# A change to a kernel

A Trainium2 kernel in Tile for eight cores. Each change is traced through the code before it is run; then its result is given, and at the end why.

## The inputs

From the reference program:

~~~python
D_MODEL = 1024
BATCH = 1
SEQ = 512
DEPTH = 2
GRID_W = 64
Q_BLOCK = 128
HEAD_DIM = 64
EPS = 1e-6
A_HEADS = 8
A_KV_HEADS = 2
A_GROUP = A_HEADS // A_KV_HEADS
A_WIDTH = A_HEADS * HEAD_DIM
A_KV_WIDTH = A_KV_HEADS * HEAD_DIM
ROPE_THETA = 10000.0
B_WIDTH = D_MODEL // 2
B_GROUPS = 8
CONV_WIDTH = 31
EVEN_IN = A_WIDTH + 2 * A_KV_WIDTH + 2 * B_WIDTH
EVEN_MIX = A_WIDTH + B_WIDTH
C_HEADS = 8
C_HEAD_DIM = D_MODEL // (2 * C_HEADS)
C_WIDTH = 2 * C_HEADS * C_HEAD_DIM
ODD_IN = 3 * C_WIDTH
REL_BUCKETS = 32
REL_MAX_DIST = 128
MOE_GROUPS = 4
MOE_PER_GROUP = 8
MOE_EXPERTS = MOE_GROUPS * MOE_PER_GROUP
MOE_TOPK = 2
MOE_HIDDEN = 512
MOE_BLOCK = 128
N_EVEN = (DEPTH + 1) // 2
N_ODD = DEPTH // 2
kernel_name = 'hybrid_gqa_conformer_diffattn_hmoe_encoder'
~~~

The reference program's inputs, by name, type and shape, before any split over the cores:

~~~text
x: bfloat16 [1, 512, 1024]
norm_mix: bfloat16 [2, 1024]
norm_ffn: bfloat16 [2, 1024]
norm_final: bfloat16 [1024]
ev_w_in: bfloat16 [1, 1024, 1792]
ev_q_norm: bfloat16 [1, 64]
ev_k_norm: bfloat16 [1, 64]
ev_conv_w: bfloat16 [1, 31, 512]
ev_conv_b: bfloat16 [1, 512]
ev_gn_g: bfloat16 [1, 512]
ev_gn_b: bfloat16 [1, 512]
ev_w_out: bfloat16 [1, 1024, 1024]
od_w_in: bfloat16 [1, 1024, 3072]
od_lam_q1: bfloat16 [1, 64]
od_lam_k1: bfloat16 [1, 64]
od_lam_q2: bfloat16 [1, 64]
od_lam_k2: bfloat16 [1, 64]
od_subln: bfloat16 [1, 128]
od_w_out: bfloat16 [1, 1024, 1024]
rel_bias: bfloat16 [32, 8]
moe_w_group: bfloat16 [2, 1024, 4]
moe_b_group: bfloat16 [2, 4]
moe_w_expert: bfloat16 [2, 1024, 32]
moe_b_expert: bfloat16 [2, 32]
moe_w1: bfloat16 [2, 32, 1024, 512]
moe_w3: bfloat16 [2, 32, 1024, 512]
moe_w2: bfloat16 [2, 32, 512, 1024]
~~~

## The kernel

This version passes the check below. Parts that the changes do not touch are left out, as marked.

~~~python
import math
import numpy as np
import concourse.bass as bass
from concourse import mybir
F32 = mybir.dt.float32
BF = mybir.dt.bfloat16
I32 = mybir.dt.int32
ALU = mybir.AluOpType
ACT = mybir.ActivationFunctionType
AX = mybir.AxisListType
ET = mybir.EngineType
GROUPS = [list(range(8))]
# ... lines 13 to 65 left out
def kernel(tc, ins, outs):
    import ml_dtypes
    nc = tc.nc
    ins = {k: v[tuple(slice(None) for _ in v.shape)] for k, v in ins.items()}
    pin = [False]
# ... lines 71 to 83 left out
    V, S, T, P, D = (Ordered(e) for e in (nc.vector, nc.scalar, nc.tensor, nc.gpsimd, nc.sync))
# ... lines 85 to 94 left out
    with contextlib.ExitStack() as es:
        cpool = es.enter_context(tc.tile_pool(name="consts", bufs=1))
        wpool = es.enter_context(tc.tile_pool(name="weights", bufs=1))
        sp = es.enter_context(tc.tile_pool(name="work", bufs=1))
        sm = es.enter_context(tc.tile_pool(name="small", bufs=1))
        s2p = es.enter_context(tc.tile_pool(name="mid", bufs=2))
        psp = es.enter_context(tc.psum_pool(name="ps", bufs=8))
        def ps(dt=F32):
            return psp.tile([128, 512 if dt == F32 else 1024], dt, tag="ps", name="ps")
        pin[0] = True
        rowa = cpool.tile([8, 128], BF, name="rowa")
        P.dma_start(out=rowa[:], in_=ins["norm_mix"][0:1].rearrange("l (k p) -> (l k) p", p=128))
        rowq = sp.tile([1, 128], BF, name="rowq")
        P.dma_start(out=rowq[:, 0:64], in_=ins["ev_q_norm"])
        P.dma_start(out=rowq[:, 64:128], in_=ins["ev_k_norm"])
        cB = cpool.tile([128, 896], BF, name="cB")
        D.dma_start(out=cB[:], in_=cb_d[:, :])
# ... lines 112 to 116 left out
        D.dma_start(out=wz[:, :, 0:64], in_=win[:, :, bass.ds(pid_sp * 64, 64)])
        D.dma_start(out=wz[:, :, 64:128], in_=win[:, :, bass.ds(kvh * 64 + 512, 64)])
# ... lines 119 to 121 left out
        D.dma_start(out=wz[:, :, 128:192], in_=win[:, :, bass.ds(kvh * 64 + 640, 64)])
        rope = sp.tile([128, 2, 4, 64], F32, tag="f1", name="rope")
        D.dma_start(out=rope[:].rearrange("p a c d -> p (a c d)"), in_=rope_d[:, :])
        cF = cpool.tile([128, 536], F32, name="cF")
        D.dma_start(out=cF[:], in_=cf_d[:, :])
        D.dma_start(out=wz[:, :, 192:256], in_=win[:, :, bass.ds(pid_sp * 64 + 768, 64)])
        D.dma_start(out=wz[:, :, 256:320], in_=win[:, :, bass.ds(pid_sp * 64 + 1280, 64)])
        rows = cpool.tile([36, 128], BF, name="rows")
        V.memset(rows[:], 0.0)
        cw2 = cpool.tile([16, 128], BF, name="cw2")
# ... lines 132 to 137 left out
        wrb = sp.tile([128, 2, 8, 36], BF, tag="xb", name="wrb")
        P.dma_start(out=cw2[0:16, 0:64], in_=ins["ev_conv_w"][0, 0:31:2, :])
        P.dma_start(out=cw2[0:15, 64:128], in_=ins["ev_conv_w"][0, 1:31:2, :])
        P.dma_start(out=rows[33:34, 64:128], in_=ins["ev_gn_g"])
        P.dma_start(out=rows[34:35, 64:128], in_=ins["ev_gn_b"])
        P.dma_start(out=rows[35:36, 64:128], in_=ins["ev_conv_b"])
        D.dma_start(out=rows[0:16, :], in_=ins["norm_mix"].rearrange("l (k p) -> (l k) p", p=128))
        D.dma_start(out=rows[16:32, :], in_=ins["norm_ffn"].rearrange("l (k p) -> (l k) p", p=128))
        D.dma_start(out=rows[32:33, :], in_=ins["od_subln"])
        pin[0] = False
        def after(inst, *deps):
            for d in deps:
                tc.add_manual_dep(inst.ins, d.ins.name,
# ... lines 151 to 153 left out
        def load(which, gate=()):
            for f in which:
                inst = f()
                after(inst, *gate)
                if len(chain) >= 2:
                    after(inst, chain[-2])
                chain.append(inst)
# ... lines 161 to 164 left out
        def moe_loads(l, tiles):
            res = []
            for t, n in zip(tiles, ("moe_w1", "moe_w3", "moe_w2")):
                res.append([
                    (lambda t=t, n=n, g=g: D.dma_start(
                        out=t[:, g],
                        in_=ins[n][l, bass.ds(pid_sp + g * 8, 1)].rearrange("o (k p) n -> p (o k) n", p=128)))
                    for g in range(4)])
            return res
        wout = wpool.tile([128, 8, 1024], BF, tag="wout", name="wout")
        wo = ins["ev_w_out"][0].rearrange("(s r p) n -> s p r n", s=2, p=64)
        moe_w = moe_tiles()
        l1_, l3_, l2_ = moe_loads(0, moe_w)
        pin[0] = True
        load([lambda s=s: D.dma_start(out=wout[s * 64:(s + 1) * 64, :, :], in_=wo[s]) for s in range(2)])
        xown = sp.tile([128, 512], BF, name="xown")
        for dh in range(2):
            D.dma_start(out=xown[dh * 64:(dh + 1) * 64, :],
                        in_=x[0, bass.ds(pid_sp * 64, 64), dh * 512:(dh + 1) * 512])
        rb2 = rowp[:, 0:72].rearrange("o (l n) -> o l n", l=2)
        D.dma_start(out=rb2[:, :, 0:4], in_=ins["moe_b_group"].unsqueeze(0))
        D.dma_start(out=rb2[:, :, 4:36], in_=ins["moe_b_expert"].unsqueeze(0))
        load([l1_[0]])
        for l in range(2):
            D.dma_start(out=wrb[:, l, :, 0:4], in_=ins["moe_w_group"][l].rearrange("(k p) n -> p k n", p=128))
            D.dma_start(out=wrb[:, l, :, 4:36], in_=ins["moe_w_expert"][l].rearrange("(k p) n -> p k n", p=128))
        load([l3_[0]])
        D.dma_start(out=ohs[:], in_=oh_d[:, :])
        D.dma_start(out=rbc[:], in_=ins["rel_bias"])
        for i, n in enumerate(("od_lam_q1", "od_lam_k1", "od_lam_q2", "od_lam_k2")):
            D.dma_start(out=lamv[:, i, :], in_=ins[n])
        D.dma_start(out=rown[:], in_=ins["norm_final"].unsqueeze(0))
        load([l1_[1], l3_[1], l1_[2], l3_[2]])
        pin[0] = False
        identB = cB[:, 0:128]
        identF = cF[:, 0:128]
        flip = [0]
        def evac(out, in_, scale=None):
            flip[0] ^= 1
            if flip[0]:
                if scale is None:
                    V.tensor_copy(out, in_)
                else:
                    V.tensor_scalar(out, in_, scale, None, ALU.mult)
            else:
                if scale is None:
                    S.copy(out, in_)
                else:
                    S.activation(out, in_, ACT.Copy, scale=scale)
        def rsq(ap):
            n = ap.free_size()
            mh = cF[:, 528:528 + n]
            if len(ap.shape) == 3:
                mh = mh.rearrange("p (a b) -> p a b", a=ap.shape[1])
            P.tensor_tensor(ap, ap, mh, ALU.pow)
        def rstd_of(xt):
            junk = sm.tile([128, 512], BF, name="junk")
            ss = sm.tile([128, 1], F32, name="ss")
            S.activation(junk[:], xt, ACT.Square, accum_out=ss[:])
            pq = ps()
            T.matmul(pq[:, 0:1], lhsT=cF[:, 128:256], rhs=ss[:], start=True, stop=True)
            r = sm.tile([128, 1], F32, name="rstd")
            V.tensor_scalar(r[:], pq[:, 0:1], 1e-6, None, ALU.add)
            rsq(r[:])
            return r
        def normalise(pn, pes, smes, ch):
# ... lines 231 to 242 stand in the diff
                n = cc.remote_dma_broadcast_einops(dst, src, remote_sem=r, **kw)
                cc.wait_inc(r, 16, acquire=[dst])
        def warm(n):
            pw = ps()
            was, pin[0] = pin[0], True
# ... lines 248 to 270 stand in the diff
            S.copy(xT[:, :, :, 1, :], pxv)
            msg = sp.tile([128, 512], BF, tag="msg", name="msg")
            V.tensor_scalar(msg[:], x1[:], r[:], None, ALU.mult)
            plg = ps()
            for c in range(4):
                for dh in range(2):
                    T.matmul(plg[:, 0:36], lhsT=xT[:, c, dh].rearrange("p q t -> p (q t)"),
                             rhs=wr[:, l, dh * 4 + c, :], start=(c + dh == 0), stop=(c + dh == 4))
            lg = sm.tile([128, 36], F32, name="lg")
            V.scalar_tensor_tensor(lg[:], plg[:, 0:36], r[:], gbc[:, l * 36:l * 36 + 36], ALU.mult, ALU.add)
            gm = sm.tile([128, 1], F32, name="gm")
            V.reduce_max(gm[:], lg[:, 0:4], axis=AX.X)
# ... lines 283 to 285 left out
            V.scalar_tensor_tensor(em[:].rearrange("p (g i) -> p g i", g=4),
                                   oh[:].unsqueeze(2).to_broadcast([128, 4, 8]), 1e30,
                                   lg[:, 4:36].rearrange("p (g i) -> p g i", g=4), ALU.mult, ALU.add)
            m8 = sm.tile([128, 8], F32, name="m8")
            V.max(m8[:], em[:])
            nm = sm.tile([128, 2], F32, name="nm")
            V.tensor_scalar(nm[:, 0:1], m8[:, 0:1], -1.0, None, ALU.mult)
            V.tensor_scalar(nm[:, 1:2], gm[:], -1.0, None, ALU.mult)
            ee = sm.tile([128, 32], F32, name="ee")
            S.activation(ee[:], em[:], ACT.Exp, bias=nm[:, 0:1])
            ge = sm.tile([128, 4], F32, name="ge")
            gs = sm.tile([128, 1], F32, name="gs")
            S.activation(ge[:], lg[:, 0:4], ACT.Exp, bias=nm[:, 1:2], accum_out=gs[:])
            ex = sm.tile([128, 32], F32, name="ex")
            den = sm.tile([128, 1], F32, name="den")
            V.scalar_tensor_tensor(ex[:], em[:], m8[:, 1:2], ee[:], ALU.is_ge, ALU.mult, accum_out=den[:])
# ... lines 302 to 304 left out
            V.reciprocal(rd[:], dg[:])
            gmsg = sm.tile([128, 32], BF, name="gmsg")
            V.tensor_scalar(gmsg[:], ex[:], rd[:], None, ALU.mult)
            ev = sp.tile([128, 8, 512], BF, tag="bigB", name="ev")
            gev = sm.tile([128, 8, 32], BF, name="gev")
            with tc.collective(replica_groups=GROUPS, shared_outs=[ev[:], gev[:]], sems=2) as cc:
                ra, rb = cc.sems
                cc.remote_dma_broadcast_einops(ev[:], msg[:], remote_sem=ra, repeat="R p f -> S p R f")
# ... lines 313 to 318 stand in the diff
            hk = V.tensor_copy(gl[:], gev[:].rearrange("p r (g i) -> p r g i", g=4)[:, :, :, bass.ds(pid_v, 1)]
                          .rearrange("p r g o -> p r (g o)"))
            hook(hk)
            M = sm.tile([128, 9, 4], BF, name="M")
            V.memset(M[:, 8, :], 0.0)
            V.tensor_scalar(M[:, 0:8, :], gl[:], 0.0, None, ALU.is_gt)
            gt = sm.tile([128, 8], BF, name="gt")
            with nc.allow_low_precision(reason="one nonzero term"):
                V.reduce_sum(gt[:], gl[:], axis=AX.X)
            pp = ps()
            pv = pp[:, 0:36].rearrange("p (r e) -> p r e", e=4)
            T.matmul(pv, lhsT=cB[0:64, 512:640], rhs=M[0:64], start=True, stop=False)
            for R in range(8):
                T.matmul(pv[:, R + 1:9, :], lhsT=cB[0:64, 640:768],
                         rhs=M[0:64, R, :].unsqueeze(1).to_broadcast([64, 8 - R, 4]),
                         start=False, stop=(R == 7))
# ... lines 335 to 339 left out
            V.tensor_tensor(t2[:], rk[:, 0:8, :], cF[:, 256:288].rearrange("p (r e) -> p r e", e=4), ALU.add)
            t3 = sm.tile([128, 8, 4], F32, name="t3")
            V.tensor_tensor(t3[:], t1[:], t2[:], ALU.mult)
            slot = sm.tile([128, 8], F32, name="slot")
            V.reduce_sum(slot[:], t3[:], axis=AX.X)
            oneh = sp.tile([128, 8, 256], BF, tag="oneh", name="oneh")
            for R in range(8):
                V.tensor_scalar(oneh[:, R, :], cB[:, 256:512], slot[:, R:R + 1], None, ALU.is_equal)
            nr4 = sm.tile([128, 4, 4], F32, name="nr4")
            V.tensor_tensor(nr4[:], rk[:, 8, :].unsqueeze(2).to_broadcast([128, 4, 4]),
                            cF[:, 352:368].rearrange("p (e k) -> p e k", e=4), ALU.is_gt)
            nr = sm.tile([128, 4], F32, name="nr")
            V.reduce_sum(nr[:], nr4[:], axis=AX.X)
            cum = sm.tile([128, 5], F32, name="cum")
            V.memset(cum[:, 0:1], 0.0)
            for e in range(4):
                V.tensor_tensor(cum[:, e + 1:e + 2], cum[:, e:e + 1], nr[:, e:e + 1], ALU.add)
            bs = sm.tile([128, 4], F32, name="bs")
            V.tensor_scalar(bs[:], cum[:, 0:4], 128.0, -63.0, ALU.mult, ALU.add)
# ... lines 359 to 361 left out
            V.tensor_tensor(o2[:], rk[:, 0:8, :], bs[:].unsqueeze(1).to_broadcast([128, 8, 4]), ALU.add)
            V.tensor_tensor(o2[:], o2[:], o1[:], ALU.mult)
            ovs = sm.tile([128, 8], F32, name="ovs")
            V.reduce_sum(ovs[:], o2[:], axis=AX.X)
            ej = sm.tile([1, 8, 4], F32, name="ej")
            V.tensor_tensor(ej[:], cum[0:1, 1:5].unsqueeze(1).to_broadcast([1, 8, 4]),
                            cF[0:1, 368:400].rearrange("p (j e) -> p j e", e=4), ALU.is_le)
            ejs = sm.tile([1, 9], F32, name="ejs")
            V.reduce_sum(ejs[:, 0:8], ej[:], axis=AX.X)
# ... lines 371 to 373 left out
            def gather(oh_t, n, xg):
                for c in range(4):
                    pgs = [ps(), ps()]
                    for R in range(8):
                        for dh in range(2):
                            h = slice(dh * 64, dh * 64 + 64)
                            T.matmul(pgs[dh][:, 0:n], lhsT=ev[h, R, c * 128:(c + 1) * 128], rhs=oh_t[h, R, :],
                                     start=(R == 0), stop=(R == 7))
                    for dh in range(2):
                        k = dh * 4 + c
                        evac(xg[:, k, :], pgs[dh][:, 0:n], scale=cols[:, 16 + l * 8 + k:17 + l * 8 + k])
# ... lines 385 to 389 left out
            for sc in range(2):
                po = ps(BF)
                for R in range(8):
                    T.transpose(po[:, R * 64:(R + 1) * 64], oneh[0:64, R, sc * 128:(sc + 1) * 128], identB[0:64, 0:64])
                evac(oneT[:, sc, :], po[:, 0:512])
                for R in range(8):
                    T.matmul(pgs_[:, sc:sc + 1], lhsT=oneh[0:64, R, sc * 128:(sc + 1) * 128], rhs=gt[0:64, R:R + 1],
                             start=(R == 0), stop=(R == 7))
            V.tensor_copy(gsl[:], pgs_[:, 0:2])
            def act_pair(hT, p1, p3, n):
                for o in range(0, n, 256):
                    q = slice(o, o + 256)
                    th = s2p.tile([128, 256], F32, tag="pe0", name="th")
                    S.activation(th[:], p1[:, q], ACT.Tanh, scale=0.5)
                    sg = s2p.tile([128, 256], F32, tag="pe1", name="sg")
                    V.scalar_tensor_tensor(sg[:], th[:], 1.0, p1[:, q], ALU.add, ALU.mult)
# ... lines 406 to 417 left out
            for pr_ in range(2):
                for dh in range(2):
                    py = ps()
                    for m in range(4):
                        for q in range(2):
                            T.matmul(py[q * 64:(q + 1) * 64, :], lhsT=hT[:, pr_ * 2 + q, m, :],
                                     rhs=w2[:, pr_ * 2 + q, m, dh * 512:(dh + 1) * 512],
                                     start=(m == 0), stop=(m == 3))
                    evac(ysl[:, pr_, dh * 512:(dh + 1) * 512], py[:], scale=gsl[:, pr_:pr_ + 1])
            ysrc = sp.tile([128, 8, 512], BF, tag="bigA", name="ysrc")
            for s in range(8):
                pc_ = ps()
                for sc in range(2):
                    for dh in range(2):
                        T.matmul(pc_[dh * 64:(dh + 1) * 64, :], lhsT=oneT[:, sc, s * 64:(s + 1) * 64],
                                 rhs=ysl[:, sc, dh * 512:(dh + 1) * 512], start=(sc == 0), stop=(sc == 1))
                evac(ysrc[:, s, :], pc_[:])
            nrv = nc.values_load(eji[0:1, 8:9], min_val=0, max_val=8,
                                 skip_runtime_bounds_check_because="a core has at most 512 tokens over 4 experts")
            with tc.For_i(0, nrv, 1) as j:
# ... lines 438 to 440 left out
                for R in range(8):
                    V.tensor_scalar(oho[:, R, :], cB[:, 256:384], ovs[:, R:R + 1], None, ALU.is_equal)
                V.tensor_scalar(ovs[:], ovs[:], -128.0, None, ALU.add)
                xo = sp.tile([128, 8, 128], BF, tag="xg", name="xo")
                gather(oho, 128, xo)
                ooT = sp.tile([128, 512], BF, tag="oneT", name="ooT")
                po = ps(BF)
                pgo = ps()
                for R in range(8):
                    T.transpose(po[:, R * 64:(R + 1) * 64], oho[0:64, R, :], identB[0:64, 0:64])
                evac(ooT[:], po[:, 0:512])
                for R in range(8):
                    T.matmul(pgo[:, 0:1], lhsT=oho[0:64, R, :], rhs=gt[0:64, R:R + 1], start=(R == 0), stop=(R == 7))
# ... lines 454 to 456 left out
                for jj, w in enumerate((w1, w3)):
                    for m in range(4):
                        for k in range(8):
                            T.matmul(pht[jj][:, m * 128:(m + 1) * 128],
                                     lhsT=w[:, bass.ds(ee_, 1), k, m * 128:(m + 1) * 128].rearrange("p o n -> p (o n)"),
                                     rhs=xo[:, k, :], start=(k == 0), stop=(k == 7))
# ... lines 463 to 465 left out
                for dh in range(2):
                    py = ps()
                    for m in range(4):
                        T.matmul(py[:], lhsT=ho[:, m, :],
                                 rhs=w2[:, bass.ds(ee_, 1), m, dh * 512:(dh + 1) * 512].rearrange("p o n -> p (o n)"),
                                 start=(m == 0), stop=(m == 3))
                    evac(yo[:, dh * 512:(dh + 1) * 512], py[:], scale=gso[:])
                for s in range(8):
                    pc_ = ps()
                    for dh in range(2):
                        T.matmul(pc_[dh * 64:(dh + 1) * 64, :], lhsT=ooT[:, s * 64:(s + 1) * 64],
                                 rhs=yo[:, dh * 512:(dh + 1) * 512], start=True, stop=True)
                    V.tensor_tensor(ysrc[:, s, :], ysrc[:, s, :], pc_[:], ALU.add)
# ... lines 479 to 489 stand in the diff
        colA = cpool.tile([128, 8], F32, name="colA")
        V.tensor_copy(colA[:], pa[:, 0:8])
        pr = ps()
        T.matmul(pr[:, 0:128], lhsT=cB[0:1, 640:768], rhs=rowq[:], start=True, stop=True)
        gqk = cpool.tile([128, 128], F32, name="gqk")
        V.tensor_copy(gqk[:], pr[:, 0:128])
        wlo = sp.tile([128, 8, 128], BF, tag="xg", name="wlo")
        whi = sp.tile([128, 8, 320], BF, tag="oneh", name="whi")
        for k in range(8):
            S.activation(whi[:, k, 0:128], wz[:, k, 0:128], ACT.Copy, scale=colA[:, k:k + 1])
# ... lines 500 to 503 left out
        def square_x(ch):
            S.activation(junk4[:], xf[:, ch, :], ACT.Square, accum_out=ss4[:, ch:ch + 1])
        hT0 = sp.tile([128, 8, 512], BF, tag="bigB", name="hT0")
        for k in range(8):
            px = ps(BF)
            for ch in range(4):
                T.transpose(px[:, ch * 128:(ch + 1) * 128], xf[:, ch, k * 128:(k + 1) * 128], identB)
            if k == 7:
                S.copy(hT0[:, k, :], px[:, 0:512])
            else:
                V.tensor_copy(hT0[:, k, :], px[:, 0:512])
            if k in (1, 3, 5):
                square_x(k // 2)
        V.tensor_tensor(whi[:, :, 128:192], wz[:, :, 128:192], colA[:].unsqueeze(2).to_broadcast([128, 8, 64]),
                        ALU.mult)
        rg = cpool.tile([128, 4, 2, 64], F32, tag="rg", name="rg")
        rs = cpool.tile([128, 4, 2, 64], F32, name="rs")
        for i in range(2):
            gi = gqk[:, i * 64:(i + 1) * 64]
            P.tensor_tensor(rg[:, :, i, :], rope[:, 0], gi.unsqueeze(1).to_broadcast([128, 4, 64]), ALU.mult)
            g4 = gi.rearrange("p (h s j) -> p h s j", h=2, s=2)
            r4 = rope[:, 1].rearrange("p c (h s j) -> p c h s j", h=2, s=2)
            o4 = rs[:, :, i, :].rearrange("p c (h s j) -> p c h s j", h=2, s=2)
            for s in range(2):
# ... lines 528 to 533 stand in the diff
            pz, c = pzs[ch // 2], ch % 2
            for k in range(8):
                T.matmul(pz[:, c * 192:(c + 1) * 192], lhsT=hT0[:, k, ch * 128:(ch + 1) * 128],
                         rhs=whi[:, k, 0:192], start=(k == 0), stop=False)
                T.matmul(pz[:, c * 192:c * 192 + 128], lhsT=hT0[:, k, ch * 128:(ch + 1) * 128],
# ... lines 539 to 547 stand in the diff
        rs4 = sm.tile([128, 4], F32, name="rs4")
        V.tensor_scalar(rs4[:], ss4[:], 1.0 / 1024, 1e-6, ALU.mult, ALU.add)
        ep4 = sm.tile([128, 4], F32, name="ep4")
        V.tensor_scalar(ep4[:], rs4[:], 1e-6, None, ALU.mult)
        rsq(rs4[:])
        prx = ps()
        for ch in range(4):
            T.matmul(prx[:, ch * 128:(ch + 1) * 128], lhsT=rs4[:, ch:ch + 1].to_broadcast([128, 128]), rhs=identF,
                     start=True, stop=True)
        warm(6)
        mixs = sp.tile([128, 512], BF, tag="mixs", name="mixs")
        hp = sp.tile([128, 544], BF, name="hp")
        P.memset(hp[:], 0.0)
        qk = sp.tile([128, 4, 5, 64], BF, tag="ysl", name="qk")
        vt = sp.tile([128, 4, 64], BF, name="vt")
        zs = [pz[:, 0:384].rearrange("p (c a d) -> p c a d", c=2, a=3) for pz in pzs]
        st = []
        def rope_a(g):
            z, c0 = zs[g], g * 2
            sq = sm.tile([128, 2, 2, 64], F32, tag="sq%d" % g, name="sq")
            S.activation(sq[:], z[:, :, 0:2, :], ACT.Square)
            s2 = sm.tile([128, 2, 2], F32, tag="s2%d" % g, name="s2")
            V.reduce_sum(s2[:], sq[:], axis=AX.X)
            rq = sm.tile([128, 2, 2], F32, tag="rq%d" % g, name="rq")
            V.scalar_tensor_tensor(rq[:], s2[:], 1.0 / 64, ep4[:, c0:c0 + 2].unsqueeze(2).to_broadcast([128, 2, 2]),
                                   ALU.mult, ALU.add)
            rsq(rq[:])
            st.append((sq, rq))
        def rope_b(g):
            z, c0 = zs[g], g * 2
            ta = sm.tile([128, 2, 2, 64], F32, tag="ta%d" % g, name="ta")
            V.tensor_tensor(ta[:], z[:, :, 0:2, :], rg[:, c0:c0 + 2], ALU.mult)
            tb = st[g][0]
            for c in range(2):
                zz = z[:, c, 0:2, :].rearrange("p a (h s j) -> p (a h) s j", h=2, s=2)
                sv = rs[:, c0 + c].rearrange("p a (h s j) -> p (a h) s j", h=2, s=2)
                tv = tb[:, c].rearrange("p a (h s j) -> p (a h) s j", h=2, s=2)
                for s in range(2):
# ... lines 586 to 596 stand in the diff
            for c in range(2):
                S.activation(vt[:, g * 2 + c, :], zs[g][:, c, 2, :], ACT.Copy, scale=rs4[:, g * 2 + c:g * 2 + c + 1])
        qT = sp.tile([128, 3, 512], BF, tag="qkT", name="qT")
        def qk_transpose(g):
            for a in (1, 0, 2):
                m = 128 if a < 2 else 64
                px = ps(BF)
                for c in range(2):
                    T.transpose(px[0:m, c * 128:(c + 1) * 128],
                                qk[:, g * 2 + c, 2 * a:min(2 * a + 2, 5), :].rearrange("p a d -> p (a d)"), identB)
                (S.copy if a == 1 else V.tensor_copy)(qT[0:m, a, g * 256:(g + 1) * 256], px[0:m, 0:256])
        rope_a(0)
        t0_ = rope_b(0)
# ... lines 610 to 636 stand in the diff
        pT = sp.tile([128, 4, 512], BF, tag="xg", name="pT")
        pn = sp.tile([128, 4, 512], BF, tag="oneh", name="pn")
        pSs = []
        for ch in range(4):
            pS = ps()
            T.matmul(pS[:], lhsT=qT[:, 0, ch * 128:(ch + 1) * 128], rhs=qT[:, 1, :], start=True, stop=False)
# ... lines 643 to 686 stand in the diff
        rv = sp.tile([128, 512], F32, tag="f3", name="rv")
        V.scalar_tensor_tensor(hc[H, :], hc[H, :], gnh[H, 0:1], prb[H, :], ALU.mult, ALU.mult)
        S.activation(rv[H, :], hc[H, :], ACT.Tanh, bias=gnh[H, 1:2])
# ... lines 690 to 695 stand in the diff
        exchange(mix[:], mixs[:].rearrange("p (s t) -> p s t", s=8), rearrange="R p S t -> S p R t")
        gbc = cpool.tile([128, 72], F32, name="gbc")
        pr2 = ps()
        T.matmul(pr2[:, 0:72], lhsT=cB[0:1, 640:768], rhs=rowp[:], start=True, stop=True)
        V.tensor_copy(gbc[:], pr2[:, 0:72])
        wr = cpool.tile([128, 2, 8, 36], F32, name="wr")
        for l in range(2):
            P.tensor_tensor(wr[:, l], wrb[:, l],
                            cols[:, 16 + l * 8:24 + l * 8].unsqueeze(2).to_broadcast([128, 8, 36]), ALU.mult)
        def w1hook(mm):
            load([l1_[3], l3_[3]], gate=(mm,))
        def w2hook(mm):
# ... lines 708 to 715 stand in the diff
            for i in range(2):
                pb = ps()
                T.matmul(pb[0:1, :], lhsT=rbc[:], rhs=ohs[:, i * 512:(i + 1) * 512], start=True, stop=True)
                S.copy(bv[:, i * 512:(i + 1) * 512], pb[0:1, :])
            P.dma_start(out=bvec_d[:, :], in_=bv[:])
            lp = sm.tile([1, 2, 64], F32, name="lp")
            V.tensor_tensor(lp[:], lamv[:, 0:4:2, :], lamv[:, 1:4:2, :], ALU.mult)
            ls = sm.tile([1, 2], F32, name="ls")
            V.reduce_sum(ls[:], lp[:], axis=AX.X)
            le = sm.tile([1, 2], F32, name="le")
            S.activation(le[:], ls[:], ACT.Exp)
            nl = sm.tile([1, 1], F32, name="nl")
            V.scalar_tensor_tensor(nl[:], le[:, 1:2], -LAM_INIT, le[:, 0:1], ALU.add, ALU.subtract)
            pl = ps()
            T.matmul(pl[:, 0:1], lhsT=cF[0:1, 400:528], rhs=nl[:], start=True, stop=True)
            nlam = cpool.tile([128, 1], F32, name="nlam")
            V.tensor_copy(nlam[:], pl[:, 0:1])
            gfin = cpool.tile([128, 512], F32, tag="rg", name="gfin")
            pg = ps()
            for dh in range(2):
                T.matmul(pg[dh * 64:(dh + 1) * 64, :], lhsT=cB[0:1, 640:704],
                         rhs=rown[:, dh * 512:512 + dh * 512], start=True, stop=True)
            S.copy(gfin[:], pg[:])
            toep = cpool.tile([128, 896], BF, tag="cw", name="toep")
# ... lines 740 to 755 stand in the diff
        hsrc = sp.tile([128, 4, 2, 64], BF, name="hsrc")
        V.tensor_tensor(hsrc[:], px[:, 0:512].rearrange("p (c h t) -> p c h t", c=4, h=2),
                        cols[:, 8:16].rearrange("p (h c) -> p c h", h=2).unsqueeze(3).to_broadcast([128, 4, 2, 64]),
                        ALU.mult)
        hall = sp.tile([128, 8, 512], BF, tag="bigA", name="hall")
        exchange(hall[:], hsrc[:].rearrange("p c h t -> p (c h t)"), repeat="R p f -> S p R f")
        h5 = hall[:].rearrange("p r (k t) -> p r k t", k=8)
# ... lines 763 to 768 stand in the diff
            for k in range(8):
# ... lines 770 to 777 stand in the diff
            for k in range(8):
# ... lines 779 to 840 stand in the diff
        for dh in range(2):
            D.dma_start(out=ov[dh], in_=fall[dh * 64:(dh + 1) * 64, :, :])
~~~

## The check

Each version is built for the chip and then run in the instruction-level simulator with its race detector on. The run must end, and the outputs must be finite and agree with the reference within bounds. A version can fail by a data race, a semaphore race, a deadlock, NaN or inf, wrong values, a read of memory that it has not written, or a refusal by the build. The simulator fills memory that was never written with NaN and refuses most reads of bytes that still belong to an earlier tile. Tile gives a tile its slot at its first write; tiles of one tag take their slots in the order in which the code first writes them, while other ready work may be reordered; a deadlock over slots is found when the kernel is built. The race detector takes semaphore waits and drains, with what follows from them, as order. Queue order serves between TensorE's matmuls and transposes, except in the row-tile case below; on another engine it does not order a compute instruction's write after an earlier compute instruction's read, whatever the distance. It also counts as data races, when nothing orders them, two engines on one PSUM bank and 32-partition quadrant, reads included; two matmuls from different row tiles of one tiling mode into one bank and quadrant; and two Pool instructions in which different Q7 cores both read or both write the same 16 partitions, the cores being counted from each operand's start partition. A wait on an engine's compute instruction covers its earlier compute instructions. Most reads of SBUF or PSUM bytes last written under another tensor's name are refused, padding included.

## Change 1, to the kernel above

~~~diff
--- before.py
+++ after.py
@@ -231,12 +231,6 @@
             rse = s2p.tile([128, 1], F32, name="rse")
             V.reciprocal(rse[:], smes[ch][:])
             V.tensor_scalar(pn[:, ch, :], pes[ch][:], rse[:], None, ALU.mult)
-        def transpose_p(pT, pn, kcs):
-            for kc in kcs:
-                px = ps(BF)
-                for ch in range(4):
-                    T.transpose(px[:, ch * 128:(ch + 1) * 128], pn[:, ch, kc * 128:(kc + 1) * 128], identB)
-                evac(pT[:, kc, :], px[:, 0:512])
         def exchange(dst, src, **kw):
             with tc.collective(replica_groups=GROUPS, shared_outs=[dst], sems=1) as cc:
                 (r,) = cc.sems
@@ -248,23 +242,25 @@
             for _ in range(n):
                 T.matmul(pw[:], lhsT=identB, rhs=cB[:, 0:512], start=True, stop=True)
             pin[0] = was
-        def out_proj(mix, wt, xres, name, hook):
-            po = ps()
+        def residual(pd, xres):
+            T.matmul(pd[:], lhsT=identF if xres.dtype == F32 else identB, rhs=xres, start=True, stop=False)
+        def out_proj(mix, wt, po, name, hook):
             for r in range(8):
                 for dh in range(2):
                     mm = T.matmul(po[dh * 64:(dh + 1) * 64, :], lhsT=mix[:, r, :],
-                                  rhs=wt[:, r, dh * 512:(dh + 1) * 512], start=(r == 0), stop=(r == 7))
+                                  rhs=wt[:, r, dh * 512:(dh + 1) * 512], start=False, stop=(r == 7))
                     if r == 0 and dh == 0:
                         hook(mm)
             xo = sp.tile([128, 512], F32, tag=name, name=name)
-            V.tensor_tensor(xo[:], po[:], xres, ALU.add)
+            V.tensor_copy(xo[:], po[:])
             return xo
-        def moe(l, x1, weights, name, hook, extra=None):
+        first_y = [None]
+        def moe(l, x1, px1, weights, name, hook, extra=None):
             w1, w3, w2 = weights
             px = ps()
             for c in range(4):
                 T.transpose(px[:, c * 128:(c + 1) * 128], x1[:, c * 128:(c + 1) * 128], identF)
-            r = rstd_of(x1[:])
+            r = rstd_of(px1[:])
             xT = sp.tile([128, 4, 2, 2, 64], F32, tag="f2", name="xT")
             pxv = px[:].rearrange("p (c h t) -> p c h t", c=4, h=2)
             V.tensor_copy(xT[:, :, :, 0, :], pxv)
@@ -313,6 +309,7 @@
                 cc.remote_dma_broadcast_einops(gev[:], gmsg[:], remote_sem=rb, repeat="R p f -> S p R f")
                 cc.wait_inc(rb, 16, acquire=[gev[:]])
                 cc.wait_inc(ra, 16, acquire=[ev[:]])
+            warm(12)
             if extra is not None:
                 extra()
             gl = sm.tile([128, 8, 4], F32, name="gl")
@@ -479,11 +476,13 @@
             yrec = sp.tile([128, 8, 512], BF, tag="bigB", name="yrec")
             exchange(yrec[:], ysrc[:], rearrange="R p S f -> S p R f")
             psu = ps()
+            residual(psu, x1[:])
+            warm(12)
             for R in range(8):
-                T.matmul(psu[:], lhsT=identB, rhs=yrec[:, R, :], start=(R == 0), stop=(R == 7))
-            x2 = sp.tile([128, 512], F32, tag=name, name=name)
-            V.tensor_tensor(x2[:], psu[:], x1[:], ALU.add)
-            return x2
+                mm = T.matmul(psu[:], lhsT=identB, rhs=yrec[:, R, :], start=False, stop=(R == 7))
+                if R == 0:
+                    first_y[0] = mm
+            return psu
         pin[0] = True
         pa = ps(BF)
         T.transpose(pa[:, 0:8], rowa[:], identB[0:8, 0:8])
@@ -528,6 +527,8 @@
                 for h in range(2):
                     P.tensor_tensor(o4[:, :, h, s, :], r4[:, :, h, s, :],
                                     g4[:, h, 1 - s, :].unsqueeze(1).to_broadcast([128, 4, 16]), ALU.mult)
+        pw_ = ps(BF)
+        T.transpose(pw_[:, 0:16], cw2[:], identB[0:16, 0:16])
         square_x(3)
         pzs = [ps(), ps()]
         for ch in range(4):
@@ -539,9 +540,13 @@
                          rhs=wlo[:, k, :], start=False, stop=(k == 7))
         V.tensor_tensor(whi[:, :, 192:320], wz[:, :, 192:320], colA[:].unsqueeze(2).to_broadcast([128, 8, 128]),
                         ALU.mult)
+        wcol = cpool.tile([128, 16], F32, name="wcol")
+        V.tensor_scalar(wcol[:], pw_[:, 0:16], 0.5, None, ALU.mult)
+        convw = cpool.tile([128, 16, 64], BF, tag="cw", name="convw")
+        V.tensor_tensor(convw[:], cF[:, 288:352].unsqueeze(1).to_broadcast([128, 16, 64]),
+                        wcol[:].unsqueeze(2).to_broadcast([128, 16, 64]), ALU.mult)
         pt = ps(BF)
         T.transpose(pt[:, 0:36], rows[:], identB[0:36, 0:36])
-        T.transpose(pt[:, 64:80], cw2[:], identB[0:16, 0:16])
         pag = ps()
         for k in range(8):
             T.matmul(pag[:], lhsT=whi[:, k, 192:320], rhs=hT0[:, k, :], start=(k == 0), stop=(k == 7))
@@ -586,11 +591,13 @@
                     V.tensor_tensor(tv[:, :, s, :], zz[:, :, 1 - s, :], sv[:, :, s, :], ALU.mult)
             V.tensor_tensor(ta[:], ta[:], tb[:], ALU.add)
             return ta
-        def rope_c(g, ta):
+        def rope_c(g, ta, between=None):
             c0 = g * 2
             V.tensor_tensor(ta[:], ta[:], st[g][1][:].unsqueeze(3).to_broadcast([128, 2, 2, 64]), ALU.mult)
             for (o, i) in ((0, 0), (2, 1)):
                 S.copy(qk[:, c0:c0 + 2, o, :], ta[:, :, i, :])
+            if between is not None:
+                between()
             V.tensor_tensor(qk[:, c0:c0 + 2, 1:5:3, :], ta[:], qk[:, c0:c0 + 2, 0:3:2, :], ALU.subtract)
             S.copy(qk[:, c0:c0 + 2, 3, :], ta[:, :, 1, :])
         def vcopy(g):
@@ -610,27 +617,25 @@
         rope_a(1)
         cols = cpool.tile([128, 36], F32, name="cols")
         V.tensor_copy(cols[:], pt[:, 0:36])
-        wcol = cpool.tile([128, 16], F32, name="wcol")
-        V.tensor_scalar(wcol[:], pt[:, 64:80], 0.5, None, ALU.mult)
-        convw = cpool.tile([128, 16, 64], BF, tag="cw", name="convw")
-        P.tensor_tensor(convw[:], cF[:, 288:352].unsqueeze(1).to_broadcast([128, 16, 64]),
-                        wcol[:].unsqueeze(2).to_broadcast([128, 16, 64]), ALU.mult)
         gnh = cpool.tile([128, 2], F32, name="gnh")
         V.tensor_scalar(gnh[:], cols[:, 33:35], 0.5, None, ALU.mult)
         rope_c(0, t0_)
         t1_ = rope_b(1)
-        vcopy(0)
         agc = sp.tile([128, 512], F32, tag="f3", name="agc")
         S.copy(agc[:], pag[:])
         rx = sp.tile([128, 512], F32, tag="f2", name="rx")
         S.copy(rx[:], prx[:])
         P.tensor_tensor(agc[:], agc[:], rx[:], ALU.mult)
+        vcopy(0)
         qk_transpose(0)
         warm(4)
-        rope_c(1, t1_)
-        qk_transpose(1)
         thg = sp.tile([64, 512], F32, tag="f1", name="thg")
         S.activation(thg[:], agc[64:128, :], ACT.Tanh, scale=0.5)
+        def conv_in():
+            V.scalar_tensor_tensor(hp[0:64, 15:527], thg[:], 1.0, agc[0:64, :], ALU.add, ALU.mult)
+            P.tensor_copy(hp[64:128, 14:526], hp[0:64, 15:527])
+        rope_c(1, t1_, conv_in)
+        qk_transpose(1)
         vcopy(1)
         pc = ps()
         T.matmul(pc[64:128, 0:1], lhsT=cF[64:128, 288:352], rhs=cols[64:128, 35:36], start=True, stop=True)
@@ -643,44 +648,51 @@
             T.matmul(pS[:], lhsT=qT[0:64, 0, ch * 128:(ch + 1) * 128], rhs=qT[0:64, 2, :], start=False, stop=True)
             pSs.append(pS)
         H = slice(64, 128)
+        cbc = cpool.tile([128, 1], F32, name="cbc")
+        V.tensor_copy(cbc[64:128, :], pc[64:128, 0:1])
+        H = slice(64, 128)
+        pcv = ps()
+        for j in range(16):
+            T.matmul(pcv[H, :], lhsT=convw[:, j, :], rhs=hp[:, 2 * j:2 * j + 512], start=(j == 0), stop=(j == 15))
+        po = ps()
+        def attend(ch, eng):
+            px = ps(BF)
+            for kc in range(4):
+                T.transpose(px[:, kc * 128:(kc + 1) * 128], pn[:, ch, kc * 128:(kc + 1) * 128], identB)
+            eng(pT[:, ch, :], px[:, 0:512])
+            for kc in range(4):
+                T.matmul(po[0:64, ch * 128:(ch + 1) * 128], lhsT=vt[:, kc, :], rhs=pT[:, ch, kc * 128:(kc + 1) * 128],
+                         start=(kc == 0), stop=(kc == 3))
         pes, smes = [], []
-        for ch in range(4):
-            mx = s2p.tile([128, 1], F32, name="mx")
-            V.reduce_max(mx[:], pSs[ch][:], axis=AX.X)
-            nmx = s2p.tile([128, 1], F32, name="nmx")
-            V.tensor_scalar(nmx[:], mx[:], -0.125, None, ALU.mult)
-            pe = s2p.tile([128, 512], BF, tag="pe0", name="pe")
-            sme = s2p.tile([128, 1], F32, name="sme")
-            S.activation(pe[:], pSs[ch][:], ACT.Exp, bias=nmx[:], scale=0.125, accum_out=sme[:])
-            pes.append(pe)
-            smes.append(sme)
-            if ch == 0:
-                cbc = cpool.tile([128, 1], F32, name="cbc")
-                V.tensor_copy(cbc[64:128, :], pc[64:128, 0:1])
-                V.scalar_tensor_tensor(hp[0:64, 15:527], thg[:], 1.0, agc[0:64, :], ALU.add, ALU.mult)
-                P.tensor_copy(hp[64:128, 14:526], hp[0:64, 15:527])
-                pcv = ps()
-                for j in range(16):
-                    T.matmul(pcv[H, :], lhsT=convw[:, j, :], rhs=hp[:, 2 * j:2 * j + 512], start=(j == 0), stop=(j == 15))
-            else:
+        hc = sp.tile([128, 512], F32, tag="f2", name="hc")
+        sqc = sp.tile([128, 512], BF, tag="sqc", name="sqc")
+        rcv = sm.tile([128, 4], F32, name="rcv")
+        pvr = ps()
+        prb = ps()
+        for ch in range(5):
+            if ch < 4:
+                mx = s2p.tile([128, 1], F32, name="mx")
+                V.reduce_max(mx[:], pSs[ch][:], axis=AX.X)
+                nmx = s2p.tile([128, 1], F32, name="nmx")
+                V.tensor_scalar(nmx[:], mx[:], -0.125, None, ALU.mult)
+                pe = s2p.tile([128, 512], BF, tag="pe0", name="pe")
+                sme = s2p.tile([128, 1], F32, name="sme")
+                S.activation(pe[:], pSs[ch][:], ACT.Exp, bias=nmx[:], scale=0.125, accum_out=sme[:])
+                pes.append(pe)
+                smes.append(sme)
+            if ch == 3:
+                S.activation(sqc[H, :], pcv[H, :], ACT.Square, bias=cbc[H, :])
+                for c in range(4):
+                    T.matmul(pvr[:, c:c + 1], lhsT=sqc[H, c * 128:(c + 1) * 128], rhs=cB[H, 768:769],
+                             start=True, stop=True)
+            if ch:
                 normalise(pn, pes, smes, ch - 1)
-        normalise(pn, pes, smes, 3)
-        hc = sp.tile([128, 512], F32, tag="f2", name="hc")
-        S.activation(hc[H, :], pcv[H, :], ACT.Identity, bias=cbc[H, :])
-        sqc = sp.tile([128, 512], BF, tag="sqc", name="sqc")
-        S.activation(sqc[H, :], pcv[H, :], ACT.Square, bias=cbc[H, :])
-        transpose_p(pT, pn, range(0, 2))
-        pvr = ps()
-        for ch in range(4):
-            T.matmul(pvr[:, ch:ch + 1], lhsT=sqc[H, ch * 128:(ch + 1) * 128], rhs=cB[H, 768:769], start=True, stop=True)
-        rcv = sm.tile([128, 4], F32, name="rcv")
-        V.tensor_scalar(rcv[:], pvr[:, 0:4], 1e-5, None, ALU.add)
-        rsq(rcv[:])
-        transpose_p(pT, pn, range(2, 4))
-        po = ps()
-        for kc in range(4):
-            T.matmul(po[0:64, :], lhsT=vt[:, kc, :], rhs=pT[:, kc, :], start=(kc == 0), stop=(kc == 3))
-        prb = ps()
+            if ch == 4:
+                V.tensor_scalar(rcv[:], pvr[:, 0:4], 1e-5, None, ALU.add)
+                rsq(rcv[:])
+                S.activation(hc[H, :], pcv[H, :], ACT.Identity, bias=cbc[H, :])
+            if ch:
+                attend(ch - 1, V.tensor_copy if ch == 4 else S.copy)
         for ch in range(4):
             T.matmul(prb[H, ch * 128:(ch + 1) * 128], lhsT=rcv[:, ch:ch + 1].to_broadcast([128, 64]), rhs=identF,
                      start=True, stop=True)
@@ -690,6 +702,8 @@
         V.tensor_scalar(hc[H, :], hc[H, :], gnh[H, 1:2], None, ALU.add)
         S.copy(mixs[0:64, :], po[0:64, :])
         V.scalar_tensor_tensor(mixs[H, :], rv[H, :], 1.0, hc[H, :], ALU.add, ALU.mult)
+        po_ = ps()
+        residual(po_, xown[:])
         warm(12)
         pin[0] = False
         mix = sp.tile([128, 8, 64], BF, tag="mix", name="mix")
@@ -708,8 +722,7 @@
             load(l2_
                  + [lambda i=i: D.dma_start(out=wod[:, :, i * 128:(i + 1) * 128],
                                             in_=wodd[:, :, bass.ds(pid_sp * 128 + i * 1024, 128)]) for i in range(3)]
-                 + [lambda: D.dma_start(out=wout1[:], in_=ins["od_w_out"][0].rearrange("(r p) n -> p r n", p=128))],
-                 gate=(mm,))
+                 , gate=(mm,))
         late = {}
         def late_constants():
             bv = sp.tile([1, 1024], BF, tag="qkT", name="bv")
@@ -740,16 +753,21 @@
             bsrc = bvec_d[:, :]
             P.dma_start(out=toep[:], in_=bass.AP(bsrc.tensor, 0, [[1, 128], [1, 896]]))
             late.update(toep=toep, nlam=nlam, gfin=gfin)
-        x1 = out_proj(mix, wout, xown[:], "x1", w1hook)
+        x1 = out_proj(mix, wout, po_, "x1", w1hook)
         wod = wpool.tile([128, 8, 384], BF, tag="wz", name="wod")
         wodd = ins["od_w_in"][0].rearrange("(k p) n -> p k n", p=128)
         wout1 = wpool.tile([128, 8, 1024], BF, tag="wout", name="wout1")
-        x2 = moe(0, x1, moe_w, "x2", w2hook, late_constants)
+        px2 = moe(0, x1, po_, moe_w, "x2", w2hook, late_constants)
         moe_w1 = moe_tiles()
         m1_, m3_, m2_ = moe_loads(1, moe_w1)
-        r = rstd_of(x2[:])
+        x2 = sp.tile([128, 512], F32, tag="x2", name="x2")
+        hk = V.tensor_copy(x2[:], px2[:])
+        wo1 = ins["od_w_out"][0].rearrange("(r p) n -> p r n", p=128)
+        load([lambda h=h: D.dma_start(out=wout1[:, h * 4:h * 4 + 4, :], in_=wo1[:, h * 4:h * 4 + 4, :])
+              for h in range(2)], gate=(first_y[0],))
+        r = rstd_of(px2[:])
         xb = sp.tile([128, 512], BF, tag="xb", name="xb")
-        V.tensor_scalar(xb[:], x2[:], r[:], None, ALU.mult)
+        V.tensor_scalar(xb[:], px2[:], r[:], None, ALU.mult)
         px = ps(BF)
         for c in range(4):
             T.transpose(px[:, c * 128:(c + 1) * 128], xb[:, c * 128:(c + 1) * 128], identB)
@@ -763,6 +781,8 @@
         def wk(k, i):
             c, dh = k // 2, k % 2
             return wod[:, dh * 4 + c, i * 128:(i + 1) * 128]
+        pin[0] = True
+        warm(12)
         qkT = sp.tile([128, 2, 512], BF, tag="qkT", name="qkT")
         for i in range(2):
             pz = ps()
@@ -770,8 +790,20 @@
                 mm = T.matmul(pz[:].rearrange("p (r t) -> p r t", r=8), lhsT=wk(k, i), rhs=h5[:, :, k, :],
                               start=(k == 0), stop=(k == 7))
                 if i == 0 and k == 0:
-                    load([m1_[0], m3_[0], m1_[1], m3_[1], m1_[2], m3_[2]], gate=(mm,))
-            evac(qkT[:, i, :], pz[:])
+                    load([m1_[0], m3_[0], m1_[1], m3_[1], m1_[2], m3_[2], m1_[3]], gate=(mm,))
+            (S.copy if i == 0 else V.tensor_copy)(qkT[:, i, :], pz[:])
+        pSs = {}
+        def scores(ch):
+            pSs[ch] = [ps(), ps()]
+            for c in range(2):
+                h = slice(c * 64, c * 64 + 64)
+                T.matmul(pSs[ch][c][:], lhsT=qkT[h, 0, ch * 128:(ch + 1) * 128], rhs=qkT[h, 1, :],
+                         start=True, stop=False)
+            for c in range(2):
+                T.matmul(pSs[ch][c][:], lhsT=cB[:, 128:256], rhs=late["toep"][:, 384 - 128 * ch:896 - 128 * ch],
+                         start=False, stop=True)
+        scores(0)
+        scores(1)
         vd = sp.tile([128, 4, 128], BF, name="vd")
         pvv = ps()
         for c4 in range(4):
@@ -779,62 +811,99 @@
                 for q in range(2):
                     T.matmul(pvv[q * 64:(q + 1) * 64, c4 * 128:(c4 + 1) * 128], lhsT=h5[:, c4 * 2 + q, k, :],
                              rhs=wk(k, 2), start=(k == 0), stop=(k == 7))
-        S.copy(vd[:].rearrange("p c d -> p (c d)"), pvv[:])
         pT = sp.tile([128, 4, 512], BF, tag="xg", name="pT1")
         pn = sp.tile([128, 4, 512], BF, tag="oneh", name="pn1")
-        for ch in range(4):
-            pes, rss = [], []
-            pSs = [ps(), ps()]
+        on = sp.tile([128, 4, 128], BF, tag="sqc", name="on")
+        sqj = sp.tile([128, 128], F32, tag="f3", name="sqj")
+        mixs1 = sp.tile([128, 512], BF, tag="mixs", name="mixs1")
+        w4 = {}
+        def small(key):
+            w4[key] = s2p.tile([128, 1], F32, tag=key[0] + str(key[2]), name=key[0])
+            return w4[key][:]
+        def maxes(ch):
             for c in range(2):
-                h = slice(c * 64, c * 64 + 64)
-                T.matmul(pSs[c][:], lhsT=qkT[h, 0, ch * 128:(ch + 1) * 128], rhs=qkT[h, 1, :], start=True, stop=False)
+                V.reduce_max(small(("mx", ch, c)), pSs[ch][c][:], axis=AX.X)
             for c in range(2):
-                T.matmul(pSs[c][:], lhsT=cB[:, 128:256], rhs=late["toep"][:, 384 - 128 * ch:896 - 128 * ch],
-                         start=False, stop=True)
-            for c in range(2):
-                mx = s2p.tile([128, 1], F32, name="mx")
-                V.reduce_max(mx[:], pSs[c][:], axis=AX.X)
-                nmx = s2p.tile([128, 1], F32, name="nmx")
-                V.tensor_scalar(nmx[:], mx[:], -0.125, None, ALU.mult)
-                pe = s2p.tile([128, 512], BF, tag="pe%d" % c, name="pe")
-                sme = s2p.tile([128, 1], F32, tag="sme%d" % c, name="sme")
-                S.activation(pe[:], pSs[c][:], ACT.Exp, bias=nmx[:], scale=0.125, accum_out=sme[:])
-                rse = s2p.tile([128, 1], F32, tag="rse%d" % c, name="rse")
-                V.reciprocal(rse[:], sme[:])
-                if c == 1:
-                    V.tensor_tensor(rse[:], rse[:], late["nlam"][:], ALU.mult)
-                pes.append(pe)
-                rss.append(rse)
-            p2 = s2p.tile([128, 512], BF, name="p2")
-            V.tensor_scalar(p2[:], pes[1][:], rss[1][:], None, ALU.mult)
-            V.scalar_tensor_tensor(pn[:, ch, :], pes[0][:], rss[0][:], p2[:], ALU.mult, ALU.add)
-        transpose_p(pT, pn, range(4))
+                V.tensor_scalar(small(("nm", ch, c)), w4["mx", ch, c][:], -0.125, None, ALU.mult)
+        pes = {}
+        def expo(ch, c):
+            pes[ch, c] = s2p.tile([128, 512], BF, tag="pe%d" % c, name="pe")
+            S.activation(pes[ch, c][:], pSs[ch][c][:], ACT.Exp, bias=w4["nm", ch, c][:], scale=0.125,
+                         accum_out=small(("se", ch, c)))
+        def ratio(ch):
+            V.reciprocal(small(("re", ch, 1)), w4["se", ch, 1][:])
+            V.scalar_tensor_tensor(small(("ra", ch, 1)), w4["re", ch, 1][:], late["nlam"][:], w4["se", ch, 0][:],
+                                   ALU.mult, ALU.mult)
+            V.reciprocal(small(("re", ch, 0)), w4["se", ch, 0][:])
+        def combine(ch):
+            S.activation(pes[ch, 1][:], pes[ch, 1][:], ACT.Copy, scale=w4["ra", ch, 1][:])
+            (V if ch == 3 else P).tensor_tensor(pn[:, ch, :], pes[ch, 0][:], pes[ch, 1][:], ALU.add)
+        def attend1(ch, eng):
+            px = ps(BF)
+            for kc in range(4):
+                T.transpose(px[:, kc * 128:(kc + 1) * 128], pn[:, ch, kc * 128:(kc + 1) * 128], identB)
+            eng(pT[:, ch, :], px[:, 0:512])
+            for kc in range(4):
+                T.matmul(poo[:, ch * 128:(ch + 1) * 128], lhsT=pT[:, ch, kc * 128:(kc + 1) * 128], rhs=vd[:, kc, :],
+                         start=(kc == 0), stop=(kc == 3))
+        def subln(ch):
+            o = poo[:, ch * 128:(ch + 1) * 128]
+            S.activation(sqj[:], o, ACT.Square, scale=w4["re", ch, 0][:], accum_out=small(("ss", ch, 0)))
+            V.tensor_scalar(small(("sv", ch, 0)), w4["ss", ch, 0][:], 1.0 / 128, 1e-5, ALU.mult, ALU.add)
+            rsq(w4["sv", ch, 0][:])
+        def subln2(ch):
+            o = poo[:, ch * 128:(ch + 1) * 128]
+            V.tensor_scalar(on[:, ch, :], o, w4["sv", ch, 0][:], w4["re", ch, 0][:], ALU.mult, ALU.mult)
+            T.transpose(pot[:, ch * 128:(ch + 1) * 128], on[:, ch, :], identB)
+        maxes(0)
+        expo(0, 0)
+        expo(0, 1)
+        S.copy(vd[:].rearrange("p c d -> p (c d)"), pvv[:])
+        scores(2)
+        maxes(1)
+        ratio(0)
+        expo(1, 0)
+        combine(0)
+        expo(1, 1)
+        maxes(2)
+        ratio(1)
+        scores(3)
         poo = ps()
-        for ch in range(4):
-            for kc in range(4):
-                T.matmul(poo[:, ch * 128:(ch + 1) * 128], lhsT=pT[:, kc, ch * 128:(ch + 1) * 128], rhs=vd[:, kc, :],
-                         start=(kc == 0), stop=(kc == 3))
-        sqo = sp.tile([128, 4, 128], F32, tag="f3", name="sqo")
-        S.activation(sqo[:].rearrange("p c d -> p (c d)"), poo[:], ACT.Square)
-        so = sm.tile([128, 4], F32, name="so")
-        V.reduce_sum(so[:], sqo[:], axis=AX.X)
-        V.tensor_scalar(so[:], so[:], 1.0 / 128, 1e-5, ALU.mult, ALU.add)
-        rsq(so[:])
-        on = sp.tile([128, 4, 128], BF, tag="sqc", name="on")
-        V.tensor_tensor(on[:], poo[:].rearrange("p (c d) -> p c d", c=4), so[:].unsqueeze(2).to_broadcast([128, 4, 128]),
-                        ALU.mult)
+        attend1(0, V.tensor_copy)
+        expo(2, 0)
+        combine(1)
+        expo(2, 1)
+        maxes(3)
+        ratio(2)
+        attend1(1, V.tensor_copy)
+        subln(0)
+        expo(3, 0)
+        combine(2)
+        expo(3, 1)
         pot = ps(BF)
-        for ch in range(4):
-            T.transpose(pot[:, ch * 128:(ch + 1) * 128], on[:, ch, :], identB)
-        mixs1 = sp.tile([128, 512], BF, tag="mixs", name="mixs1")
+        subln2(0)
+        subln(1)
+        ratio(3)
+        combine(3)
+        attend1(2, S.copy)
+        subln2(1)
+        subln(2)
+        attend1(3, V.tensor_copy)
+        subln2(2)
+        subln(3)
+        subln2(3)
         V.tensor_scalar(mixs1[:], pot[:, 0:512], cols[:, 32:33], 1.0 - LAM_INIT, ALU.mult, ALU.mult)
+        po1 = ps()
+        residual(po1, x2[:])
+        warm(8)
+        pin[0] = False
         mix1 = sp.tile([128, 8, 64], BF, tag="mix", name="mix1")
         exchange(mix1[:], mixs1[:].rearrange("p (s t) -> p s t", s=8), rearrange="R p S t -> S p R t")
-        x3 = out_proj(mix1, wout1, x2[:], "x1", lambda mm: load([m1_[3], m3_[3], m2_[0]], gate=(mm,)))
-        x4 = moe(1, x3, moe_w1, "x2", lambda mm: load(m2_[1:], gate=(mm,)))
-        r = rstd_of(x4[:])
+        x3 = out_proj(mix1, wout1, po1, "x1", lambda mm: load([m3_[3], m2_[0]], gate=(mm,)))
+        px4 = moe(1, x3, po1, moe_w1, "x2", lambda mm: load(m2_[1:], gate=(mm,)))
+        r = rstd_of(px4[:])
         fo = sp.tile([128, 512], BF, tag="xb", name="fo")
-        V.scalar_tensor_tensor(fo[:], x4[:], r[:], late["gfin"][:], ALU.mult, ALU.mult)
+        V.scalar_tensor_tensor(fo[:], px4[:], r[:], late["gfin"][:], ALU.mult, ALU.mult)
         fall = sp.tile([128, 8, 512], BF, tag="bigA", name="fall")
         exchange(fall[:], fo[:], repeat="R p f -> S p R f")
         ov = outs[0][0].rearrange("(r t) (h f) -> h t r f", t=64, h=2)
~~~

### Trace

1. Hunks in order.
- `transpose_p` is removed.
- `residual` is added. `out_proj` accumulates onto a preloaded bank. `moe` takes `px1` and returns `psu`, and gains two `warm(12)` calls.
- `cw2` gets its own bank `pw_`; `wcol` and `convw` move to V and earlier.
- `rope_c` gets a callback; `conv_in` moves into it.
- Layer-0 attention becomes a five-trip loop with `attend(ch)`; `po`, `pcv`, `pvr`, `prb` are requested before it.
- `residual(po_, xown[:])` is added. The `wout1` load splits in two, gated on `first_y[0]`.
- Layer-1 attention is rewritten under `pin[0] = True` as a hand-ordered pipeline, with `small()` tiles from `s2p` under tags such as `mx0`, `se1`, `re0`.
- The tail uses `po1`, `px4`.

2. `residual`. `start=True` over [128,512] fp32 covers one bank on all four quadrants, clearing and then setting every bit. `out_proj` then writes `po[0:64]` and `po[64:128]` with `start=False`. By the Trainium skill's PSUM page a matmul without `first_mm` adds where the bit is set, so the sum is residual plus product. `warm` writes its own `pw` bank. `identF` pairs with the F32 `x1`, `identB` with the BF `xown`. Values agree.

3. `px1` in PSUM. Is there a two-engine clash on the bank? V copies `po` to `xo`, then S runs Square on `px1`. Both reads name the same tile, and Tile serializes two engines on one bank of one tensor. The same holds for `px2` (V copy, S Square, V scale) and `px4`. Each VectorE instruction has one PSUM tensor input; `gfin` is in SBUF. Closed.

4. `pw_` and `convw`. `cw2` is transposed to `pw_[:, 0:16]`, `wcol` scales it and `convw` is written on V from SBUF operands. These come before the matmuls on `convw`, and `toep` takes tag `cw` only later.

5. `conv_in`. `thg` on S needs `agc` after P's product with `rx`. V writes `hp[0:64, 15:527]`, P copies it to the upper half, and the `pcv` matmuls follow. In code order S issues `thg` before the copies of `rope_c(1)`, so no cycle forms. `vcopy(0)` only moves later.

6. Layer-0 loop.
- `ch=0` makes `pe` 0.
- `ch=1` makes `pe` 1, normalises 0, then `attend(0)` writes `px`, `pT[:, 0]` and `po[0:64, 0:128]`.
- `ch=2` makes `pe` 2, whose slot was freed by `normalise(0)`.
- `ch=3` adds Square and `pvr`.
- `ch=4` normalises 3 and calls `attend(3)`.

The `pT` layout is [key, ch, kc·128+query], matching the right-hand slice. Each 128-column group in `po` is finished before the next `start=True` clears bits, so no partial sum is lost. PSUM peak is four `pS`, `pcv`, `px`, `po`: seven of eight, with `pc` freed by `cbc`. Tag `f2` passes from `rx` to `hc` after P's read. Closed.

7. Loads. `first_y[0]` is the first `yrec` matmul; `wout1` takes tag `wout` after `out_proj` has read the old tile. `m1_` is fully loaded in the score hook, then `m3_[3]`, `m2_[0]`, then `m2_[1:]`. All groups are covered.

8. Layer-1 PSUM in code order. Scores 0 and 1 take four slots and `pvv` one. Scores 2 follow `expo(0, *)` and the `vd` copy, so at most four older slots remain. Scores 3 follow `expo(1, *)`. Then `px`, `poo`, `px`, `pot`. At no first write are eight older tiles still awaiting later readers.

9. Layer-1 `small()` tiles. The tag is `key[0] + str(key[2])`, with `ch` absent, and `s2p` has `bufs=2`. So each tag allows two live channels. Tags one at a time:
- `nm0/1`: `maxes(2)` follows `expo(0, *)`; `maxes(3)` follows `expo(1, *)`. Fine.
- `se0/1`: `expo(2, *)` follows `ratio(0)`; `expo(3, *)` follows `ratio(1)`. Fine.
- `ra1`: `ratio(2)` follows `combine(0)`. Fine.
- `pe0/1`: `expo(2, 0)` follows `combine(0)`. Fine.
- `sv0`: `subln(2)` follows `subln2(0)`. Fine.

10. Tag `re0`. Is it also freed in time? It is written by `V.reciprocal(small(("re", ch, 0)), ...)` in `ratio(ch)`. It is read by `subln(ch)` (S, `scale=w4["re", ch, 0]`) and `subln2(ch)` (V, second scalar). The calls in order:
- `ratio(0)`: slot 1.
- `ratio(1)`: slot 2.
- `ratio(2)`: needs a third.
- `attend1(1, ...)`, `subln(0)`, ..., `subln2(0)`: last read of the first.

At `ratio(2)` neither earlier tile has been read by its `subln2`. The third `re0` must wait for `subln2(0)`, which is a later V instruction. The w4 keys include `ch`, so the later reads really name the old tiles.

11. Could V run `subln2(0)` first? Its inputs need only `attend1(0)` and `subln(0)`, so a free scheduler might. But the stretch runs with `pin[0] = True`, and V is `Ordered(nc.vector)`. The body of `Ordered` is left out; its name, and `warm` setting the pin to hold its matmuls in place, suggest each engine keeps code order. Then the reciprocal of `ratio(2)` stands before `subln2(0)` on V and waits on it: a cycle. `ratio(3)` repeats this against `subln2(1)`.

12. Weighing. Arithmetic, banks and loads close. The `re0` tag holds three live tiles in two slots, and the only reader able to free one is queued behind the writer on the same engine. Given pinned order, that is certain on every schedule and is met at build, before any race or value check. The remaining doubt is what the omitted pin code enforces. The forecast is a slot deadlock.

Verdict before the run: it deadlocks (chance of passing: 13 in 100).

### Result

The version deadlocked.

~~~text
concourse.bass_interp.DeadlockException: Deadlock detected!
Tile re_1851 (needed by I-1852, InstReciprocal from kernel.py::79) is waiting for a slot of tag 're0' of pool 'mid' (bufs=2); all of that tag's slots are held by re_1790, re_1812.
If the tiles on a line above must be live at the same time, raise bufs= for their tag or give some of them another tag.
Core 0, ins I-1858, InstTensorCopy from kernel.py::79 deadlocked waiting for instruction I-1852, InstReciprocal from kernel.py::79 to start in instruction I-1858
Core 0, ins I-1859, InstMatmult from kernel.py::79 deadlocked waiting for instruction I-1858, InstTensorCopy from kernel.py::79 to complete in instruction I-1859
Core 0, ins I-1866, InstTensorScalarPtr from kernel.py::79 deadlocked waiting for instruction I-1864, InstActi
~~~

## Trying a fix

Step 10 found it: re_1851 is the third re0 tile, I-1852 the reciprocal in ratio(2); re_1790 and re_1812 are those of ratio(0) and ratio(1). A repair must supply a third slot, and a fourth if needed, without moving subln2; the tag line in small does so.

~~~diff
--- before.py
+++ after.py
@@ -819,5 +819,6 @@
         w4 = {}
         def small(key):
-            w4[key] = s2p.tile([128, 1], F32, tag=key[0] + str(key[2]), name=key[0])
+            odd = "b" if key[0] == "re" and key[1] % 2 else ""
+            w4[key] = s2p.tile([128, 1], F32, tag=key[0] + str(key[2]) + odd, name=key[0])
             return w4[key][:]
         def maxes(ch):
~~~

Even and odd values of ch now use separate tags of two slots each, so all four re0 tiles can be live together. The other small tags and pe0/pe1 release their oldest tile before a third is written. The cost is two more tags of [128, 1] tiles, small unless SBUF is nearly full. A race or wrong value later in the change may still have been hidden by the build failure, but the layer-1 arithmetic and PSUM order recount cleanly. Chance of passing: 81 in 100.

The patched version passed the check.

The pass confirms that more slots for `re0` let the kernel build and give right values; the patched version was not run on a chip. It cures the fault, adds no order and gives up no overlap. "must supply a third slot" is too strong: a reordering that frees one earlier would also serve. Three slots would do, since `subln2(0)` precedes `ratio(3)`. The second `re1` tag was not needed.

## Why change 1 failed

A tile's slot returns only after its last access, for these tiles the last reader, a rule of Tile that the message shows at work. When that reader is queued in pinned order on the same engine behind the write that needs the slot, and no other slot of the tag can come free, no schedule helps. Before the change each `rse` was consumed within its own `ch` trip, in the same loop body that wrote it, so two slots sufficed.

On a chip. The build stops while the instructions are being ordered, so no program exists and nothing reaches a chip.

The trace in hindsight. Steps 9 to 11 decided it, with the right tag.

Step 6 is false in "seven of eight": in code order both `pSs[0]` and `pSs[1]` have been read before `attend(0)`, leaving two score banks, `pcv`, `px` and `po`, so five; four scores plus `pcv` is also five.

Step 11 is false in "need only `attend1(0)` and `subln(0)`": `subln(0)` reads the `poo` bank that the `attend1(1)` matmuls write first, and Tile serializes that pair, so `attend1(1)` is needed too. Its copy is itself VectorE work behind `ratio(2)`.

Step 11 guessed at the left-out `Ordered`; the message's wait for I-1852 "to start" bears out that VectorE kept its order. The repeat at `ratio(3)` was never reached in the failing version, and in the patched version odd values of `ch` have their own tag.

Step 12 is false in "the only reader able to free one": `subln2(1)` would free the second holder, but it too is VectorE work behind `ratio(2)`, so the cycle stands. Step 1 is false in that `wcol` moves to V: it was on V before, and only `convw` changes engine. Step 7's "score hook" is the first q/k projection matmul, which comes before `scores(0)`.

To carry over. When helper calls are spread into a hand-ordered pipeline, count for each tag how many tiles are live together, first written and with their last reader still to be issued, and compare with `bufs`; a tag that omits the loop index needs this most.
